# Adaptive-norm transformer block with two feed-forwards and block-gated and differential attention

A Trainium2 kernel in raw Bass, and a series of changes to it. Each change is traced through the code, then its result is given.

Weight blocks arrive by DMA in four `raw` slots; the scalar engine writes their high part to `whi`, the vector engine the remainder to `wlo`, and the tensor engine sums three products per output in `bank`. `s_hi` and `s_lo` count half blocks, and waits name their totals through `half_done(n, t)`, which is 2n + t + 1. After the first feed-forward and the projections, cached keys are turned and scored for the samples, and a prompt loop over c = 0 to 7 interleaves prompt attention with the weighted cache values. Many SBUF buffers share addresses and all eight PSUM banks are reused, so semaphores order each new writer behind the last reader. On the vector engine, `ch.link` makes the queue wait until a step is complete.

## The inputs

The reference program's inputs, by name, type and shape:

~~~text
x_prompt: float32 [1, 256, 1024]
x_sample: float32 [8, 1, 1024]
cache_k_moba: float32 [1, 80, 128, 8, 64]
cache_v_moba: float32 [1, 80, 128, 8, 64]
cache_k_diff: float32 [1, 80, 128, 4, 128]
cache_v_diff: float32 [1, 80, 128, 4, 128]
page_table: int32 [8, 8]
c_prompt: float32 [1, 1024]
c_sample: float32 [8, 1024]
w_ada: float32 [1, 1024, 9216]
b_ada: float32 [1, 9216]
norm_ffn1: float32 [1, 1024]
ffn1_w_gate: float32 [1, 1024, 2816]
ffn1_w_up: float32 [1, 1024, 2816]
ffn1_w_down: float32 [1, 2816, 1024]
norm_mix: float32 [1, 1024]
w_in: float32 [1, 1024, 5120]
qn_moba: float32 [1, 64]
kn_moba: float32 [1, 64]
qn_diff: float32 [1, 64]
kn_diff: float32 [1, 64]
lambda_q1: float32 [1, 64]
lambda_k1: float32 [1, 64]
lambda_q2: float32 [1, 64]
lambda_k2: float32 [1, 64]
subln_diff: float32 [1, 128]
w_branch_moba: float32 [1, 512, 1024]
w_branch_diff: float32 [1, 512, 1024]
w_out: float32 [1, 1024, 1024]
norm_ffn2: float32 [1, 1024]
ffn2_w_gate: float32 [1, 1024, 2816]
ffn2_w_up: float32 [1, 1024, 2816]
ffn2_w_down: float32 [1, 2816, 1024]
~~~

## The kernel

This version passes the check below. Parts that the changes do not touch are left out, as marked.

~~~python
from contextlib import ExitStack
import numpy as np
import concourse.bass as bass
from concourse import mybir
F32 = mybir.dt.float32
F32R = mybir.dt.float32r
I32 = mybir.dt.int32
ALU = mybir.AluOpType
ACT = mybir.ActivationFunctionType
AX = mybir.AxisListType
P = 128
D = 1024
KC = D // P
TP = 256
TS = 8
T = TP + TS
FF = 2816
FC = FF // P
NPAIR = FC // 2
NMOD = 9
PAST = 1024
PAGE = 128
NPG = PAST // PAGE
NPHYS = 80
EPS = 1e-6
LAM_INIT = 0.2
UNIT = 2048
SLOTS = 4
ADAC = NMOD * D // 512
KVS = 3
BIG = 1e30
W_FF1, W_DN1 = 0, 22
W_QKV, W_GATE, W_BR, W_OUT = 34, 46, 54, 58
W_FF2, W_DN2 = 62, 84
ADA_PRO = 4
# ... lines 36 to 46 left out
PLAN = stream_plan()
# ... lines 48 to 59 left out
WHERE, FILLS, BEFORE = slots()
LENT = SLOTS - 1
LENT_LAST = max(n for kind, n, *_ in PLAN if kind == "w" and n < W_GATE and WHERE[(kind, n)] == LENT)
def slot_of(key):
    return WHERE[key]
def landed(key):
    return 16 * FILLS[key]
CW = {}
# ... lines 68 to 75 left out
NCONST = _columns()
def slope_of_row(j):
    return 2.0 ** -(j + 1) if j < 8 else 2.0 ** (-2.0 * ((j - 8) // 2 + 1))
def constants():
    c = np.zeros((P, NCONST), np.float32)
    def put(name, a):
        c[:, CW[name][0]:CW[name][0] + CW[name][1]] = a
# ... lines 83 to 111 left out
class Chain:
    def __init__(self, eng, sem):
        self.eng, self.sem, self.base, self.n = eng, sem, 0, 0
    def link(self, ins):
        ins.then_inc(self.sem, 1)
        self.n += 1
        self.eng.wait_ge(self.sem, self.base + self.n)
    def enter(self, i, first, per):
        self.base, self.n, self.per = self.n + (i - first) * per, 0, per
        self.at = self.base
    def leave(self, before, count):
        assert self.n == self.per
        self.base, self.n = 0, before + count * self.per
def build(nc, A, O):
    ctx = ExitStack()
    with ctx:
        at = [((nc.sbuf_base + 31) // 32) * 32]
        end = nc.sbuf_usable_end
        def place(name, shape, dt=F32, where=None):
            size = int(np.prod(shape[1:])) * 4
            where = where if where is not None else at
            h = nc.alloc_sbuf_tensor_at(name, shape, dt, offset=where[0])
            where[0] = (where[0] + size + 31) // 32 * 32
            assert where[0] <= end, (name, where[0], end)
            return h
        def sem(name):
            return ctx.enter_context(nc.semaphore(name))
        const = place("const", [P, NCONST])
        raw_at = [at[0] + 4 * UNIT * s for s in range(SLOTS)]
        raw = [place(f"raw{s}", [P, UNIT]) for s in range(SLOTS)]
        whi = [place(f"whi{s}", [P, UNIT], F32R) for s in range(2)]
        wlo = [place(f"wlo{s}", [P, UNIT], F32R) for s in range(2)]
        x = place("x", [P, KC, T])
        hhi_at = at[0]
        hhi = place("hhi", [P, KC, T], F32R)
        hlo_at = at[0]
        hlo = place("hlo", [P, KC, T], F32R)
        mod = place("mod", [P, NMOD * KC, 9])
        par = place("par", [P, NROWS])
        adarow = place("adarow", [P, 512])
        csilu = place("csilu", [P, KC, 32])
        work_at = at[0]
        work = place("work", [P, KC, T])
        rstd = place("rstd", [P, 2, T])
        misc = place("misc", [P, 64])
        tmps = place("tmps", [P, 2, TS])
        region = at[0]
        r = [region]
        ahi = place("ahi", [P, FC, T], F32R, r)
# ... lines 161 to 187 left out
        sqb = place("sqb", [P, 2, T], where=r)
        r = [area]
        kTs = [[place(f"kTs{a}{s}", [P, 512], where=r) for s in range(2)] for a in "AB"]
        r = [area]
        prob = place("prob", [P, PAST], where=r)
        b0 = place("b0", [P, P], where=r)
        ecur = place("ecur", [P, P], where=r)
        dcur = place("dcur", [TS, P], where=r)
        plog = [place(f"plog{h}", [P, 384], where=r) for h in range(2)]
        pts_at = r[0]
        r = [area]
        om = place("om", [P, 2, 512], where=r)
        r = [pts_at]
        pts = [place(f"pts{h}", [P, 384], where=r) for h in range(2)]
        ncur = place("ncur", [P, 1], where=r)
        ev0 = place("ev0", [P, P], where=r)
        osq = place("osq", [P, 4, T], where=[hhi_at + 4 * T * 4])
        r = [hlo_at]
        wpad = [place(f"wpad{s}", [P, NPG, 2, 56], where=r) for s in range(2)]
        bank = ctx.enter_context(nc.psum_tensor("bank", [P, 8, 512], F32))
        def C(name, lo=0, hi=None):
            a, w = CW[name]
            return const[:, a + lo:a + (w if hi is None else hi)]
        ident = C("ident")
        s_raw = [sem(f"raw_landed{s}") for s in range(SLOTS)]
        s_rows, s_crow, s_x, s_const = sem("rows_landed"), sem("crow_landed"), sem("x_landed"), sem("const_landed")
        s_const_late = sem("late_const_landed")
        s_hi, s_lo, s_gemm = sem("hi_ready"), sem("lo_ready"), sem("gemm_done")
        s_ada, s_adarow, s_sel, s_mod = sem("ada_multiplied"), sem("adarow_ready"), sem("ada_turned"), sem("mod_ready")
# ... lines 217 to 249 left out
        def km(w):
            return w[0].rearrange("(k p) n -> p k n", p=P)
        def ff_block(w, i):
            return km(w)[:, :, bass.ds(i * 256, 256)]
# ... lines 254 to 268 left out
        def half_view(tensor, key, t):
            n = key[1]
            nk, w = (KC, 256) if W_FF1 <= n < W_DN1 or W_FF2 <= n < W_DN2 else fixed_block(n)[1:]
            return tensor[:, 0:nk * w].rearrange("p (k n) -> p k n", k=nk)[:, :, t * w // 2:(t + 1) * w // 2]
        def half_done(n, t):
            return 2 * n + t + 1
        CACHE_K = (A["cache_k_moba"][0].rearrange("n t h d -> n t (h d)"), A["cache_k_diff"][0].rearrange("n t h d -> n t (h d)"))
        CACHE_V = (A["cache_v_moba"][0].rearrange("n t h d -> n t (h d)"), A["cache_v_diff"][0].rearrange("n t h d -> n t (h d)"))
        def kv_slot(ab, use):
            if use % KVS < KVS - 1:
                return kv[ab][use % KVS]
            return kv_lent[ab]
        def load_half(eng, ab, cache, s, half, use):
            for q in range(4):
                g = 4 * half + q
                page = eng.value_load(A["page_table"][s:s + 1, g:g + 1], min_val=0, max_val=NPHYS - 1)
                eng.dma_start(kv_slot(ab, use)[:, q, :], cache[bass.ds(page, 1)].rearrange("a t d -> (a t) d")).then_inc(s_kv[ab][use % KVS], 16)
        def kv_landed(use):
            return 64 * (use // KVS + 1)
# ... lines 288 to 300 left out
        def chunk_of(ab, g):
            return (g + 2 * ab) % 4
        def turned_chunk(eng, ab, s, g, copy):
            eng.wait_ge(s_kTp[ab], NPG * s + g + 1)
            if NPG * s + g >= 2:
                eng.wait_ge(s_kS[ab], NPG * s + g - 1)
            copy(kTs[ab][g % 2][:, :], bank[:, 2 + 2 * (g % 2) + ab, :]).then_inc(s_kTs[ab], 1)
        def gate(eng, s, func):
            eng.wait_ge(s_gemm, half_done(W_GATE + s, 1))
            b = 2 if s == 7 else 0
            nc.scalar.activation(gT[:, 2 * s:2 * s + 2, :], bank[:, b:b + 2, 0:T], func).then_inc(s_sig, 1)
        @block.sync
        def _(sp):
# ... lines 314 to 323 left out
            def load_ada(c, half, key, shift=0):
                slot_free(key, shift)
                src = A["w_ada"][0].rearrange("(k p) n -> p k n", p=P)[:, 4 * half:4 * half + 4, bass.ds(c * 512, 512)]
                s = slot_of(key)
                sp.dma_start(raw[s][:, :].rearrange("p (k n) -> p k n", k=4), src).then_inc(s_raw[s], 16)
            def load_w(n):
                src, nk, w = fixed_block(n)
                slot_free(("w", n))
                s = slot_of(("w", n))
                sp.dma_start(raw[s][:, 0:nk * w].rearrange("p (k n) -> p k n", k=nk), src).then_inc(s_raw[s], 16)
            def load_ff(w, i, key, shift=0):
                slot_free(key, shift)
                s = slot_of(key)
                sp.dma_start(raw[s][:, :].rearrange("p (k n) -> p k n", k=KC), ff_block(w, i)).then_inc(s_raw[s], 16)
# ... lines 338 to 340 left out
            def ff1_step(i, first, rate):
                d = i - first if rate else 0
                load_ff(gate_w[0], i, ("w", W_FF1 + 2 * first), 2 * d)
                load_ada(ADA_PRO + i, 0, ("ada", ADA_PRO + first, 0), d)
                load_ada(ADA_PRO + i, 1, ("ada", ADA_PRO + first, 1), d)
                load_ff(up_w[0], i, ("w", W_FF1 + 2 * first + 1), 2 * d)
# ... lines 347 to 375 left out
            def ff2_pair(i, key_pair, d):
                load_ff(gate_w[1], i, ("w", W_FF2 + 2 * key_pair), 2 * d)
                load_ff(up_w[1], i, ("w", W_FF2 + 2 * key_pair + 1), 2 * d)
# ... lines 379 to 394 left out
        def _(pool):
            late = CW["dist"][0]
            pool.dma_start(const[:, 0:late], A["consts"][:, 0:late]).then_inc(s_const, 16)
            pool.wait_ge(s_sil, 1)
            pool.dma_start(const[:, late:NCONST], A["consts"][:, late:NCONST]).then_inc(s_const_late, 16)
            pool.wait_ge(s_gemm, half_done(W_QKV - 1, 1))
            for use in range(KVS - 1):
                kv_load(pool, 1, use)
            turned = 0
            for u in range(12):
# ... lines 405 to 415 left out
                srcs = ksts[:, :] if kind == 1 else vtoks[:, f0:f0 + 256]
                pool.dma_start(dst, src).then_inc(s_rowout, 16)
                pool.dma_start(dsts, srcs).then_inc(s_rowout, 16)
            for use in range(KVS - 1, 4 * TS):
                kv_load(pool, 1, use)
        @block.scalar
        def _(a):
# ... lines 423 to 426 left out
            def hi(n, t, key=None, d=0):
                key = key or ("w", n)
                s = slot_of(key)
                a.wait_ge(s_raw[s], landed(key) + 16 * d)
                if not (isinstance(n, int) and n < 2):
                    recut = isinstance(n, int) and n in (W_BR, W_BR + 1, W_OUT, W_OUT + 1)
                    a.wait_ge(s_gemm, half_done(n, 1 if recut else t) - 4)
                nc.scalar.activation(half_view(whi[key[1] % 2], key, t), half_view(raw[s], key, t), ACT.Copy).then_inc(s_hi, 1)
            def ada_row(c):
                a.wait_ge(s_ada, c + 1)
                if not (isinstance(c, int) and c == 0):
                    a.wait_ge(s_sel, c)
                nc.scalar.activation(adarow[:, :], bank[:, 4, :], ACT.Copy).then_inc(s_adarow, 1)
            def squares(cb, ready, count):
                a.wait_ge(ready, count)
                nc.scalar.activation(work[:, 2 * cb:2 * cb + 2, :], x[:, 2 * cb:2 * cb + 2, :], ACT.Square).then_inc(s_sq, 1)
            def root(ap, ready, count, done):
                a.wait_ge(ready, count)
                nc.scalar.activation(ap, ap, ACT.Sqrt).then_inc(done, 1)
            def norm_hi(t):
                sh = 3 * t * KC
                for c in range(KC):
                    a.wait_ge(s_h, KC * t + c + 1)
                    nc.scalar.activation(hhi[:, c, 0:TP], work[:, c, 0:TP], ACT.Identity, bias=mod[:, sh + c, 0:1]).then_inc(s_hhi, 1)
            def silu(i, base, pairs):
                a.wait_ge(s_gemm, half_done(base + 2 * i, 1))
                if not (isinstance(i, int) and i + pairs == 0):
                    a.wait_ge(s_act, pairs + i)
                nc.scalar.activation(sil[:, :, :], bank[:, 0:2, 0:T], ACT.Silu).then_inc(s_sil, 1)
            def act_hi(i, pairs):
                a.wait_ge(s_act, pairs + i + 1)
                nc.scalar.activation(ahi[:, bass.ds(2 * i, 2), :], act[:, :, :], ACT.Copy).then_inc(s_ahi, 1)
            def ff_turn(i, base, pairs, key_i, d, ada):
                k = lambda u: ("w", base + 2 * key_i + u)
                first = isinstance(i, int) and i == 0
                hi(base + 2 * i + 1, 1, k(1), d)
                if ada and not first:
                    ada_row(ADA_PRO + i)
                silu(i, base, pairs)
                if ada and first:
                    ada_row(ADA_PRO + i)
                hi(base + 2 * i + 2, 0, k(2), d)
                hi(base + 2 * i + 2, 1, k(2), d)
                hi(base + 2 * i + 3, 0, k(3), d)
                act_hi(i, pairs)
# ... lines 472 to 491 left out
            def y_out(cb):
                a.wait_ge(s_yT, cb + 1)
                nc.scalar.activation(yst[:, :, cb * 256:cb * 256 + 256], bank[:, 4, :].rearrange("p (a n) -> p a n", a=2), ACT.Copy).then_inc(s_ys, 1)
                nc.scalar.activation(ysts[:, cb * 256:cb * 256 + 256], bank[0:TS, 5, 0:256], ACT.Copy).then_inc(s_ys, 1)
            def down(first, ada):
                for m in range(3, 27 if ada else 24):
# ... lines 498 to 509 left out
            def tokens(w, tk):
# ... lines 511 to 516 left out
                dsts = ksts[:, :] if kind == 1 else vtoks[:, f0:f0 + 256]
                nc.scalar.activation(dst, bank[:, 4, :].rearrange("p (a n) -> p a n", a=2), ACT.Copy).then_inc(s_tok, 1)
                nc.scalar.activation(dsts, bank[0:TS, 5, 0:256], ACT.Copy).then_inc(s_tok, 1)
            nsq = tk = 0
            for u in range(14):
# ... lines 522 to 537 left out
                if kind < 2:
                    dst = (qT, kT)[kind]
                    nc.scalar.activation(dst[:, c0:c0 + 2, :], src, ACT.Copy)
                    if nsq:
                        a.wait_ge(s_nsum, nsq)
                    nc.scalar.activation(sqb[:, :, :], src, ACT.Square).then_inc(s_proj, 1)
                    nsq += 1
                else:
                    nc.scalar.activation(vT[p][:, :, :], src, ACT.Copy).then_inc(s_proj, 1)
            for s in range(TS):
                if s == 0:
# ... lines 549 to 563 left out
            def prompt_exp(c):
                for h in range(2):
                    a.wait_ge(s_plog, 2 * c + h + 1)
                    o = 16 * h + 16
                    nc.scalar.activation(plog[h][:, 0:128], plog[h][:, 0:128], ACT.Exp, bias=stat[:, o + 3:o + 4], accum_out=stat[:, o + 5:o + 6])
                    nc.scalar.activation(plog[h][:, 128:384], plog[h][:, 128:384], ACT.Exp, bias=stat[:, o + 4:o + 5],
                                         accum_out=stat[:, o + 6:o + 7]).then_inc(s_pexp, 1)
            a.wait_ge(s_pT, 1)
            nc.scalar.activation(probT[:, :, :], bank[:, 6:8, :].rearrange("p a (g r) -> p (a g) r", g=4), ACT.Copy).then_inc(s_pTs, 1)
            a.wait_ge(s_pTs, 1)
            a.wait_ge(s_wzero, 1)
            def pad_weights(c):
                if c >= 2:
                    a.wait_ge(s_pv, 4 * (c - 1))
                nc.scalar.activation(wpad[c % 2][:, :, :, 24:32], probT[:, :, :].rearrange("p g (a r) -> p g a r", a=2)[:, :, :, 8 * c:8 * c + 8],
                                     ACT.Copy).then_inc(s_wpad, 1)
            pad_weights(0)
            pad_weights(1)
            a.wait_ge(s_dps, 1)
            nc.scalar.activation(dcur[:, :], bank[0:TS, 3, 0:P], ACT.Copy).then_inc(s_dcur, 1)
            npp = 0
            prompt_exp(0)
            for c in range(KC):
                for h in range(2 if c < 4 else 1):
                    npp += 1
                    a.wait_ge(s_ppT, npp)
                    if c:
                        a.wait_ge(s_po, c)
                    nc.scalar.activation(pts[h][:, :], bank[:, 6 + h, 0:384], ACT.Copy).then_inc(s_pps, 1)
                if c + 1 < KC:
                    prompt_exp(c + 1)
                a.wait_ge(s_po, c + 1)
                ins = nc.scalar.activation(qT[:, c, 0:TP], bank[:, 2, 0:TP], ACT.Copy)
                if c >= 4:
                    ins = nc.scalar.activation(osq[:, c - 4, 0:TP], bank[:, 2, 0:TP], ACT.Square)
                ins.then_inc(s_pout, 1)
                if c + 2 < KC:
                    pad_weights(c + 2)
                if 1 <= c <= 2:
                    hi(W_BR + c - 1, 0)
                    hi(W_BR + c - 1, 1)
            a.wait_ge(s_samp, 1)
            a.wait_ge(s_pout, KC)
            nc.scalar.activation(osq[:, :, TP:T], qT[:, 4:8, TP:T], ACT.Square).then_inc(s_osq, 1)
            nc.scalar.activation(hhi[:, 0:4, :], qT[:, 0:4, :], ACT.Copy).then_inc(s_ohi, 1)
            root(osq[:, :, :], s_ovar, 5, s_orstd)
            a.wait_ge(s_o, 1)
            nc.scalar.activation(hhi[:, 4:8, :], qT[:, 4:8, :], ACT.Copy).then_inc(s_ohi, 1)
            for m in range(4, 10):
                hi(W_BR + m // 2, m % 2)
                if m == 7:
                    nc.scalar.activation(gT[:, 12:16, :], gT[:, 12:16, :], ACT.Sigmoid).then_inc(s_sigend, 1)
            a.wait_ge(s_mix, 1)
            nc.scalar.activation(ahi[:, 0:4, :], gT[:, 0:4, :], ACT.Copy).then_inc(s_ahi, 1)
            hi(W_OUT + 1, 0)
            hi(W_OUT + 1, 1)
            a.wait_ge(s_mix, 2)
            nc.scalar.activation(ahi[:, 4:8, :], gT[:, 4:8, :], ACT.Copy).then_inc(s_ahi, 1)
            for m in range(4, 11):
                if m in (6, 8, 10):
                    squares((m - 6) // 2, s_xup, 5 + (m - 6) // 2)
                hi(W_OUT + m // 2, m % 2)
            squares(3, s_xup, 8)
            root(rstd[:, 0, :], s_var, 3, s_rstd)
            nc.scalar.activation(misc[:, 20:21], misc[:, 21:22], ACT.Silu)
            norm_hi(2)
# ... lines 630 to 637 left out
        def _(v):
            ch = Chain(v, s_vch)
            dve = nc.vector
            def lo(n, t, key=None, d=0):
                key = key or ("w", n)
                s = slot_of(key)
                v.wait_ge(s_raw[s], landed(key) + 16 * d)
                v.wait_ge(s_hi, half_done(n, t))
                dve.tensor_tensor(half_view(wlo[key[1] % 2], key, t), half_view(raw[s], key, t), half_view(whi[key[1] % 2], key, t).bitcast(F32),
                                  ALU.subtract).then_inc(s_lo, 1)
            def mod_add(c):
                v.wait_ge(s_sel, c + 1)
                b = par[:, bass.ds(R_BADA + 4 * c, 4)].unsqueeze(2).broadcast_to([P, 4, 9])
                dve.tensor_tensor(mod[:, bass.ds(4 * c, 4), :], bank[:, 5, 0:36].rearrange("p (t m) -> p t m", t=4), b, ALU.add).then_inc(s_mod, 1)
            def coefficients(t, row):
                m0 = (3 * t + 1) * KC
                gain = par[:, row:row + KC].unsqueeze(2).broadcast_to([P, KC, 9])
                ch.link(dve.scalar_tensor_tensor(out=mod[:, m0:m0 + KC, :], in0=mod[:, m0:m0 + KC, :], scalar=1.0, in1=gain, op0=ALU.add, op1=ALU.mult))
            def variance(t):
                v.wait_ge(s_ssum, t + 1)
                ch.link(dve.tensor_scalar(rstd[:, 0, :], bank[:, 6, 0:T], 1.0 / D, EPS, ALU.mult, ALU.add))
                dve.reciprocal(rstd[:, 0, :], rstd[:, 0, :]).then_inc(s_var, 1)
            def norm_rows(t):
                v.wait_ge(s_rstd, t + 1)
                sh, sc = 3 * t * KC, (3 * t + 1) * KC
                ws = work[:, :, TP:T]
                ch.link(dve.tensor_tensor(ws, x[:, :, TP:T], rstd[:, 0:1, TP:T].broadcast_to([P, KC, TS]), ALU.mult))
                ch.link(dve.tensor_tensor(ws, ws, mod[:, sc:sc + KC, 1:9], ALU.mult))
                ch.link(dve.tensor_tensor(ws, ws, mod[:, sh:sh + KC, 1:9], ALU.add))
                ch.link(dve.tensor_copy(hhi[:, :, TP:T], ws))
                ch.link(dve.tensor_tensor(hlo[:, :, TP:T], ws, hhi[:, :, TP:T].bitcast(F32), ALU.subtract))
                def scaled(c):
                    dve.scalar_tensor_tensor(out=work[:, c, 0:TP], in0=x[:, c, 0:TP], scalar=mod[:, sc + c, 0:1], in1=rstd[:, 0, 0:TP],
                                             op0=ALU.mult, op1=ALU.mult).then_inc(s_h, 1)
                scaled(0)
                for c in range(KC):
                    if c + 1 < KC:
                        scaled(c + 1)
                    v.wait_ge(s_h, KC * t + c + 1)
                    v.wait_ge(s_hhi, KC * t + c + 1)
                    dve.scalar_tensor_tensor(out=hlo[:, c, 0:TP], in0=work[:, c, 0:TP], scalar=mod[:, sh + c, 0:1], in1=hhi[:, c, 0:TP].bitcast(F32),
                                             op0=ALU.add, op1=ALU.subtract).then_inc(s_hlo, 1)
            def act_mul(i, base, pairs):
                v.wait_ge(s_sil, pairs + i + 1)
                v.wait_ge(s_gemm, half_done(base + 2 * i + 1, 1))
                dve.tensor_tensor(act[:, :, :], sil[:, :, :], bank[:, 2:4, 0:T], ALU.mult).then_inc(s_act, 1)
            def act_lo(i, ahis):
                v.wait_ge(s_ahi, ahis + i + 1)
                dve.tensor_tensor(alo[:, bass.ds(2 * i, 2), :], act[:, :, :], ahi[:, bass.ds(2 * i, 2), :].bitcast(F32), ALU.subtract).then_inc(s_alo, 1)
            def ff_turn(i, base, pairs, ahis, key_i, d, ada):
                k = lambda u: ("w", base + 2 * key_i + u)
                lo(base + 2 * i + 1, 1, k(1), d)
                lo(base + 2 * i + 2, 0, k(2), d)
                lo(base + 2 * i + 2, 1, k(2), d)
                lo(base + 2 * i + 3, 0, k(3), d)
                act_mul(i, base, pairs)
                act_lo(i, ahis)
                if ada:
                    mod_add(ADA_PRO + i)
            def x_update(b, m0, gate):
# ... lines 698 to 704 left out
                ch.link(dve.tensor_tensor(tmps[:, :, :], bank[:, b:b + 2, TP:T], mod[:, g:g + 2, 1:9], ALU.mult))
                dve.tensor_tensor(x[:, m0:m0 + 2, TP:T], x[:, m0:m0 + 2, TP:T], tmps[:, :, :], ALU.add).then_inc(s_xup, 1)
            x_update.n = 0
            ch.link(dve.memset(csilu[:, :, :], 0.0))
# ... lines 709 to 712 left out
            v.wait_ge(s_const, 16)
            v.wait_ge(s_zero, 1)
            ch.link(dve.tensor_tensor(misc[:, 0:1], par[:, R_LQ:R_LQ + 1], par[:, R_LK:R_LK + 1], ALU.mult))
            dve.tensor_scalar(misc[:, 2:4], C("half"), misc[:, 0:1], None, ALU.mult).then_inc(s_par, 1)
            ch.link(dve.tensor_scalar(misc[:, 8:9], par[:, R_QNA:R_QNA + 1], 0.125, None, ALU.mult))
            ch.link(dve.tensor_scalar(misc[:, 9:10], par[:, R_QNB:R_QNB + 1], 0.125, None, ALU.mult))
            ch.link(dve.tensor_copy(misc[:, 10:11], par[:, R_KNA:R_KNA + 1]))
            ch.link(dve.tensor_copy(misc[:, 11:12], par[:, R_KNB:R_KNB + 1]))
            ch.link(dve.tensor_scalar(misc[:, 12:13], par[:, R_SUB:R_SUB + 1], 1.0 - LAM_INIT, None, ALU.mult))
            mod_add(0)
            for r2 in range(2):
                v.wait_ge(s_xT, r2 + 1)
                dve.tensor_copy(x[:, 4 * r2:4 * r2 + 4, :], bank[:, 0:4, 0:T]).then_inc(s_xfirst, 1)
            v.wait_ge(s_lamexp, 1)
            ch.link(dve.tensor_tensor(misc[:, 6:7], misc[:, 5:6], misc[:, 4:5], ALU.subtract))
            ch.link(dve.tensor_scalar(misc[:, 6:7], misc[:, 6:7], -LAM_INIT, None, ALU.add))
            ch.link(dve.tensor_scalar(misc[:, 7:8], C("coeflam"), misc[:, 6:7], C("coef1"), ALU.mult, ALU.add))
            variance(0)
            for c in range(1, ADA_PRO):
                mod_add(c)
            v.wait_ge(s_mod, ADA_PRO)
            coefficients(0, R_N1)
            lo(W_FF1, 0)
            norm_rows(0)
            lo(W_FF1, 1)
            lo(W_FF1 + 1, 0)
            ff_turn(0, W_FF1, 0, 0, 0, 0, True)
            with v.Fori(1, NPAIR - 1) as i:
                ff_turn(i, W_FF1, 0, 0, 1, i - 1, True)
            ff_turn(NPAIR - 1, W_FF1, 0, 0, NPAIR - 1, 0, True)
            def down(first, gate, ada):
                for m in range(3, 27 if ada else 24):
                    if ada and m == 4:
                        v.wait_ge(s_mod, 6)
# ... lines 747 to 763 left out
            def head_variance(u):
                v.wait_ge(s_nsum, nk)
                if nk > 1:
                    v.wait_ge(s_qk, nk - 1)
                ch.link(dve.tensor_scalar(rstd[:, :, :], bank[:, 6:8, 0:T], 1.0 / 64, EPS, ALU.mult, ALU.add))
                dve.reciprocal(rstd[:, :, :], rstd[:, :, :]).then_inc(s_nvar, 1)
            def head_norm(u):
                ab, kind, p = u // 6, u % 6 // 2, u % 2
                v.wait_ge(s_nrstd, nk)
                dst = (qT, kT)[kind][:, 4 * ab + 2 * p:4 * ab + 2 * p + 2, :]
                g = 8 + 2 * kind + ab
                dve.scalar_tensor_tensor(out=dst, in0=dst, scalar=misc[:, g:g + 1], in1=rstd[:, :, :], op0=ALU.mult, op1=ALU.mult).then_inc(s_qk, 1)
# ... lines 776 to 790 left out
            def pad_q(s):
                if s >= 2:
                    for ab in range(2):
                        v.wait_ge(s_kS[ab], NPG * (s - 1))
                for h in range(2):
                    ins = dve.tensor_scalar(qpad[s % 2][:, :, 30 + h], qT[:, :, TP + s], C("half", h, h + 1), None, ALU.mult)
                ins.then_inc(s_qpad, 1)
# ... lines 798 to 813 left out
            for s in range(TS):
                for g in range(NPG):
                    if g == 4 and s <= 6:
                        lo(W_GATE + s + 1, 1)
                    turned_chunk(v, 1, s, g, dve.tensor_copy)
                    if g == 2 and 1 <= s < TS - 1:
                        pad_q(s + 1)
                if s < 6:
                    lo(W_GATE + s + 2, 0)
            for ab in range(2):
                v.wait_ge(s_kS[ab], NPG * TS)
            v.wait_ge(s_const_late, 16)
            ch.link(dve.tensor_scalar(b0[:, :], C("distrow"), C("negslope"), None, ALU.mult))
            blk = stat[:, 8:12]
            ch.link(dve.tensor_reduce(blk, bank[:, 6:8, :].rearrange("p a (b n) -> p (a b) n", n=256), AX.X, ALU.add))
            bm = blk.unsqueeze(1).broadcast_to([P, 4, 4])
            bn = blk.unsqueeze(2).broadcast_to([P, 4, 4])
            gt = stat[:, 16:32].rearrange("p (n m) -> p n m", n=4)
            eq = stat[:, 32:48].rearrange("p (n m) -> p n m", n=4)
            ch.link(dve.tensor_tensor(gt, bm, bn, ALU.is_gt))
            ch.link(dve.tensor_tensor(eq, bm, bn, ALU.is_equal))
            ch.link(dve.tensor_tensor(eq, eq, C("tri").rearrange("p (n m) -> p n m", n=4), ALU.mult))
            ch.link(dve.tensor_tensor(gt, gt, eq, ALU.add))
            ch.link(dve.tensor_reduce(stat[:, 12:16], gt, AX.X, ALU.add))
            ch.link(dve.tensor_scalar(stat[:, 12:16], stat[:, 12:16], 2.5, -BIG, ALU.is_gt, ALU.mult))
            ch.link(dve.tensor_scalar(stat[:, 12:16], stat[:, 12:16], C("rowA"), None, ALU.mult))
            pen = stat[:, 12:16].unsqueeze(2).broadcast_to([P, 4, 2])
            ch.link(dve.tensor_tensor(stat[:, 48:56].rearrange("p (b g) -> p b g", b=4), C("pageslope").rearrange("p (b g) -> p b g", b=4), pen, ALU.add))
            for g in range(NPG):
                ins = dve.scalar_tensor_tensor(out=prob[:, 128 * g:128 * g + 128], in0=bank[:, 6 + g // 4, 128 * (g % 4):128 * (g % 4) + 128],
                                               scalar=stat[:, 48 + g:49 + g], in1=b0[:, :], op0=ALU.add, op1=ALU.add)
            ch.link(ins)
            ch.link(dve.tensor_reduce(stat[:, 2:3], prob[:, :], AX.X, ALU.max))
            ch.link(dve.tensor_tensor(stat[:, 2:3], stat[:, 2:3], ncur[:, :], ALU.max))
            dve.tensor_scalar(stat[:, 3:4], stat[:, 2:3], -1.0, None, ALU.mult).then_inc(s_logit, 1)
            v.wait_ge(s_prob, 1)
            ch.link(dve.tensor_tensor(stat[:, 6:7], stat[:, 4:5], stat[:, 5:6], ALU.add))
            ch.link(dve.reciprocal(stat[:, 6:7], stat[:, 6:7]))
            ch.link(dve.tensor_tensor(stat[:, 6:7], stat[:, 6:7], misc[:, 7:8], ALU.mult))
            dve.tensor_scalar(prob[:, :], prob[:, :], stat[:, 6:7], None, ALU.mult).then_inc(s_pscaled, 1)
            ch.link(dve.tensor_tensor(stat[:, 5:6], stat[:, 5:6], stat[:, 6:7], ALU.mult))
            dve.tensor_scalar(ecur[:, :], C("perm"), stat[:, 5:6], None, ALU.mult).then_inc(s_diag, 1)
            v.wait_ge(s_gemm, half_done(W_GATE + 7, 1))
            for buf in range(2):
                ins = dve.memset(wpad[buf][:, :, :, :], 0.0)
            ins.then_inc(s_wzero, 1)
            def prompt_logits(c):
                for h in range(2):
                    j = 2 * c + h
                    v.wait_ge(s_psc, j + 1)
                    o = 16 * h + 16
                    if c:
                        v.wait_ge(s_ppT, min(2 * c, 8) + max(c - 4, 0))
                    ch.link(dve.scalar_tensor_tensor(out=plog[h][:, :], in0=C("dist"), scalar=-slope_of_row(j), in1=bank[:, h, 0:384], op0=ALU.mult, op1=ALU.add))
                    ch.link(dve.tensor_reduce(stat[:, o:o + 3], plog[h][:, :].rearrange("p (a n) -> p a n", n=128), AX.X, ALU.max))
                    ch.link(dve.tensor_tensor(stat[:, o + 1:o + 2], stat[:, o + 1:o + 2], stat[:, o + 2:o + 3], ALU.max))
                    dve.tensor_scalar(stat[:, o + 3:o + 5], stat[:, o:o + 2], -1.0, None, ALU.mult).then_inc(s_plog, 1)
            def o_variance(cols, src, count):
                v.wait_ge(s_osum, count)
                ch.link(dve.tensor_scalar(cols, src, 1.0 / P, EPS, ALU.mult, ALU.add))
                dve.reciprocal(cols, cols).then_inc(s_ovar, 1)
            prompt_logits(0)
            for c in range(KC):
                for h in range(2):
                    j = 2 * c + h
                    o = 16 * h + 16
                    v.wait_ge(s_pexp, j + 1)
                    ch.link(dve.reciprocal(stat[:, o + 8:o + 10], stat[:, o + 5:o + 7]))
                    if c >= 4 and h == 1:
                        ch.link(dve.tensor_scalar(stat[:, o + 8:o + 10], stat[:, o + 8:o + 10], misc[:, 6:7], None, ALU.mult))
# ... lines 884 to 894 left out
                if 1 <= c <= 2:
                    lo(W_BR + c - 1, 0)
                    lo(W_BR + c - 1, 1)
                if c % 4 == 3:
                    v.wait_ge(s_pvd, c // 4 + 1)
                    if c > 3:
                        v.wait_ge(s_ext, c // 4)
                    dve.tensor_tensor(om[:, 0, :], bank[:, 4, :], C("maskA"), ALU.mult)
                    dve.tensor_tensor(om[:, 1, :], bank[:, 5, :], C("maskB"), ALU.mult).then_inc(s_om, 1)
                if c >= 5:
                    o_variance(osq[:, c - 5, 0:TP], bank[:, 7, 0:TP], c - 4)
            o_variance(osq[:, 3, 0:TP], bank[:, 7, 0:TP], 4)
            v.wait_ge(s_ext, 2)
            dve.tensor_copy(qT[:, :, TP:T], bank[:, 3, 0:64].rearrange("p (c s) -> p c s", c=KC)).then_inc(s_samp, 1)
            v.wait_ge(s_pout, KC)
            v.wait_ge(s_ohi, 1)
            dve.tensor_tensor(hlo[:, 0:4, :], qT[:, 0:4, :], hhi[:, 0:4, :].bitcast(F32), ALU.subtract).then_inc(s_olo, 1)
            o_variance(osq[:, :, TP:T], bank[:, 7, TP:TP + 32].rearrange("p (c s) -> p c s", s=TS), 5)
            v.wait_ge(s_orstd, 1)
            dve.scalar_tensor_tensor(out=qT[:, 4:8, :], in0=qT[:, 4:8, :], scalar=misc[:, 12:13], in1=osq[:, :, :], op0=ALU.mult, op1=ALU.mult).then_inc(s_o, 1)
            v.wait_ge(s_ohi, 2)
            v.wait_ge(s_o, 1)
            dve.tensor_tensor(hlo[:, 4:8, :], qT[:, 4:8, :], hhi[:, 4:8, :].bitcast(F32), ALU.subtract).then_inc(s_olo, 1)
            for q in range(4):
                ab, half = q // 2, q % 2
                for m in range(4 + 2 * q, 6 + 2 * q):
                    if m < 10:
                        lo(W_BR + m // 2, m % 2)
                v.wait_ge(s_gemm, half_done(W_BR + q, 1))
                if q == 0:
                    v.wait_ge(s_sig, TS)
                if q == 3:
                    v.wait_ge(s_sigend, 1)
                g = gT[:, 8 * ab + 4 * half:8 * ab + 4 * half + 4, :]
                ins = dve.tensor_tensor(g, bank[:, 4 * half:4 * half + 4, 0:T], g, ALU.mult)
                if ab == 0:
                    ins.then_inc(s_turned_g, 1)
                else:
                    ch.link(ins)
                    ga = gT[:, 4 * half:4 * half + 4, :]
                    dve.tensor_tensor(ga, ga, g, ALU.add).then_inc(s_mix, 1)
            for half in range(2):
                v.wait_ge(s_ahi, NPAIR + half + 1)
# ... lines 938 to 956 left out
        def _(pe):
            mm = nc.tensor.matmul
            def product(b, slot, k, w, col, xh, xl, start, stop):
                wh = whi[slot][:, k * w + col:k * w + col + P]
                wl = wlo[slot][:, k * w + col:k * w + col + P]
                out = bank[:, b, 0:T]
                mm(out, wh, xh, start=start, stop=False)
                mm(out, wh, xl, start=False, stop=False)
                return mm(out, wl, xh, start=False, stop=stop)
            def block_half(b, n, parity, half, xh, xl, nk=KC, w=256, k0=0, first=True, last=True, chunks=None):
                pe.wait_ge(s_lo, half_done(n, half))
                per = w // P // 2
# ... lines 969 to 992 left out
            def norm_sum(t, cb):
                pe.wait_ge(s_sq, 4 * t + cb + 1)
                for c in (2 * cb, 2 * cb + 1):
                    ins = mm(bank[:, 6, 0:T], C("ones"), work[:, c, :], start=(c == 0), stop=(c == KC - 1))
                if cb == 3:
                    ins.then_inc(s_ssum, 1)
# ... lines 999 to 1016 left out
            pe.wait_ge(s_par, 2)
            mm(bank[:, 6, 0:2], C("ones"), misc[:, 2:4], start=True, stop=True).then_inc(s_lamsum, 1)
            for c in range(1, ADA_PRO):
                ada(c)
# ... lines 1021 to 1025 left out
            def ff_gate(i, n, pairs, chunks=None):
                if not (isinstance(i, int) and i + pairs == 0):
                    pe.wait_ge(s_sil, pairs + i)
                for t in range(2):
                    block_half(0, n, 0, t, hhi, hlo, chunks=chunks)
            def ff_up(i, n, pairs):
                if not (isinstance(i, int) and i + pairs == 0):
                    pe.wait_ge(s_act, pairs + i)
                for t in range(2):
                    block_half(2, n, 1, t, hhi, hlo)
# ... lines 1036 to 1131 left out
            pe.wait_ge(s_ecur, 1)
            mm(bank[:, 7, 0:1], ev0[:, :], C("ones", 0, 1), start=True, stop=True).then_inc(s_cur, 1)
            def chunk_turn(s, g):
                for ab in range(2):
# ... lines 1136 to 1179 left out
            def prompt_scores(c):
                for h in range(2):
                    r0, r1 = 64 * h, 64 * h + 64
                    mm(bank[:, h, 0:128], qT[r0:r1, c, 0:128], kT[r0:r1, c, 0:128], start=True, stop=True)
                    mm(bank[:, h, 128:384], qT[r0:r1, c, 128:256], kT[r0:r1, c, 0:256], start=True, stop=True).then_inc(s_psc, 1)
            pe.wait_ge(s_sig, 7)
            prompt_scores(0)
            pe.wait_ge(s_pscaled, 1)
            for g in range(NPG):
                ins = mm(bank[:, 6 + g // 4, P * (g % 4):P * (g % 4) + P], prob[:, P * g:P * g + P], C("perm"), start=True, stop=True)
            ins.then_inc(s_pT, 1)
            pe.wait_ge(s_diag, 1)
            pe.wait_ge(s_sig, TS)
            mm(bank[0:TS, 3, 0:P], C("sel8"), ecur[:, :], start=True, stop=True).then_inc(s_dps, 1)
            def o_sum(c):
                pe.wait_ge(s_pout, c + 1)
                if c > 4:
                    pe.wait_ge(s_ovar, c - 4)
                mm(bank[:, 7, 0:TP], C("ones"), osq[:, c - 4, 0:TP], start=True, stop=True).then_inc(s_osum, 1)
            npp = 0
            pe.wait_ge(s_pTs, 1)
            pe.wait_ge(s_dcur, 1)
            for c in range(KC):
                if c == 4:
                    pe.wait_ge(s_om, 1)
                pe.wait_ge(s_wpad, c + 1)
                w0 = 24 - 8 * (c % 4)
                for half in range(2):
                    for ab in range(2):
                        use = 16 + 2 * c + half
                        pe.wait_ge(s_kv[ab][use % KVS], kv_landed(use))
                        for q in range(4):
                            ins = mm(bank[32 * q:32 * q + 32, 4 + ab, :], wpad[c % 2][:, 4 * half + q, ab, w0:w0 + 32], kv_slot(ab, use)[:, q, :],
                                     start=(half == 0 and c % 4 == 0), stop=(half == 1 and q > 0 and c % 4 == 3))
                        ins.then_inc(s_pv, 1)
# ... lines 1215 to 1225 left out
                        ins = nc.tensor.transpose(bank[:, 6 + h, P * e:P * e + P], plog[h][:, P * e:P * e + P], ident)
                    ins.then_inc(s_ppT, 1)
                    npp += 1
                if c + 1 < KC:
                    pe.wait_ge(s_plog, 2 * c + 2)
                    prompt_scores(c + 1)
                pe.wait_ge(s_pps, npp)
                if c:
                    pe.wait_ge(s_pout, c)
                if c >= 5:
                    o_sum(c - 1)
                for h in range(2 if c < 4 else 1):
                    wd = 64 if c < 4 else 128
                    v0 = P * c + 64 * h
                    out = bank[64 * h:64 * h + wd, 2, :]
                    mm(out[:, 0:TP], vtok[:, 0, v0:v0 + wd], pts[h][:, 0:256], start=True, stop=False)
                    ins = mm(out[:, 128:TP], vtok[:, 1, v0:v0 + wd], pts[h][:, 256:384], start=False, stop=True)
                ins.then_inc(s_po, 1)
                if c % 4 == 3:
                    pe.wait_ge(s_om, c // 4 + 1)
                    for f in range(KC):
                        ins = mm(bank[:, 3, TS * f + c - 3:TS * f + c + 1], om[:, f // 4, P * (f % 4):P * (f % 4) + P], C("sel4"), start=True, stop=True)
                    ins.then_inc(s_ext, 1)
            o_sum(KC - 1)
            pe.wait_ge(s_osq, 1)
            pe.wait_ge(s_ovar, 4)
            mm(bank[:, 7, TP:TP + 32].rearrange("p (c s) -> p c s", s=TS), C("ones"), osq[:, :, TP:T], start=True, stop=True).then_inc(s_osum, 1)
            for q in range(4):
                n = W_BR + q
                ab, half = q // 2, q % 2
                pe.wait_ge(s_olo, ab + 1)
                if q == 1:
                    pe.wait_ge(s_ovar, 5)
                if q >= 2:
                    pe.wait_ge(s_turned_g, q - 1)
                for t in range(2):
                    block_half(4 * half, n, n % 2, t, hhi, hlo, nk=4, w=512, k0=4 * ab)
            for cb in range(4):
                n = W_OUT + cb
                if cb == 0:
                    pe.wait_ge(s_mix, 1)
                if cb >= 2:
# ... lines 1268 to 1282 left out
OUTS = [("y_prompt", (1, TP, D)), ("y_sample", (TS, 1, D)),
# ... lines 1284 to 1287 left out
DIRECT = ["x_prompt", "x_sample", "cache_k_moba", "cache_v_moba", "cache_k_diff", "cache_v_diff", "page_table", "w_ada",
          "ffn1_w_gate", "ffn1_w_up", "ffn1_w_down", "w_in", "w_branch_moba", "w_branch_diff", "w_out",
          "ffn2_w_gate", "ffn2_w_up", "ffn2_w_down"]
def kernel(**inputs):
# ... lines 1292 to 1303 left out
    A = {k: nc.dram_tensor(f"in_{k}", a.shape, mybir.dt.from_np(a.dtype), kind="ExternalInput").ap() for k, a in arrays.items()}
    O = {k: nc.dram_tensor(f"out_{k}", s, F32, kind="ExternalOutput").ap() for k, s in OUTS}
# ... lines 1306 to 1309 left out
~~~

## The check

Each version is built for the chip and then run in the instruction-level simulator with its race detector on. The run must end, and the outputs must be finite and agree with the reference within bounds. A version can fail by a data race (a PSUM bank conflict among them), a semaphore race, a deadlock, NaN or inf, wrong values, a read of memory that it has not written, or a refusal by the build. The simulator fills memory that was never written with NaN and refuses most reads of bytes that still belong to an earlier tile.

## Change 1, to the kernel above

~~~diff
--- before.py
+++ after.py
@@ -142,7 +142,6 @@
         whi = [place(f"whi{s}", [P, UNIT], F32R) for s in range(2)]
         wlo = [place(f"wlo{s}", [P, UNIT], F32R) for s in range(2)]
         x = place("x", [P, KC, T])
-        hhi_at = at[0]
         hhi = place("hhi", [P, KC, T], F32R)
         hlo_at = at[0]
         hlo = place("hlo", [P, KC, T], F32R)
@@ -201,7 +200,8 @@
         pts = [place(f"pts{h}", [P, 384], where=r) for h in range(2)]
         ncur = place("ncur", [P, 1], where=r)
         ev0 = place("ev0", [P, P], where=r)
-        osq = place("osq", [P, 4, T], where=[hhi_at + 4 * T * 4])
+        r = [area]
+        osq = place("osq", [P, 4, T], where=r)
         r = [hlo_at]
         wpad = [place(f"wpad{s}", [P, NPG, 2, 56], where=r) for s in range(2)]
         bank = ctx.enter_context(nc.psum_tensor("bank", [P, 8, 512], F32))
@@ -593,10 +593,7 @@
                 if c + 1 < KC:
                     prompt_exp(c + 1)
                 a.wait_ge(s_po, c + 1)
-                ins = nc.scalar.activation(qT[:, c, 0:TP], bank[:, 2, 0:TP], ACT.Copy)
-                if c >= 4:
-                    ins = nc.scalar.activation(osq[:, c - 4, 0:TP], bank[:, 2, 0:TP], ACT.Square)
-                ins.then_inc(s_pout, 1)
+                nc.scalar.activation(qT[:, c, 0:TP], bank[:, 2, 0:TP], ACT.Copy).then_inc(s_pout, 1)
                 if c + 2 < KC:
                     pad_weights(c + 2)
                 if 1 <= c <= 2:
@@ -604,15 +601,14 @@
                     hi(W_BR + c - 1, 1)
             a.wait_ge(s_samp, 1)
             a.wait_ge(s_pout, KC)
-            nc.scalar.activation(osq[:, :, TP:T], qT[:, 4:8, TP:T], ACT.Square).then_inc(s_osq, 1)
+            nc.scalar.activation(osq[:, :, :], qT[:, 4:8, :], ACT.Square).then_inc(s_osq, 1)
             nc.scalar.activation(hhi[:, 0:4, :], qT[:, 0:4, :], ACT.Copy).then_inc(s_ohi, 1)
-            root(osq[:, :, :], s_ovar, 5, s_orstd)
+            nc.scalar.activation(gT[:, 12:16, :], gT[:, 12:16, :], ACT.Sigmoid).then_inc(s_sigend, 1)
+            root(osq[:, :, :], s_ovar, 1, s_orstd)
             a.wait_ge(s_o, 1)
             nc.scalar.activation(hhi[:, 4:8, :], qT[:, 4:8, :], ACT.Copy).then_inc(s_ohi, 1)
             for m in range(4, 10):
                 hi(W_BR + m // 2, m % 2)
-                if m == 7:
-                    nc.scalar.activation(gT[:, 12:16, :], gT[:, 12:16, :], ACT.Sigmoid).then_inc(s_sigend, 1)
             a.wait_ge(s_mix, 1)
             nc.scalar.activation(ahi[:, 0:4, :], gT[:, 0:4, :], ACT.Copy).then_inc(s_ahi, 1)
             hi(W_OUT + 1, 0)
@@ -868,10 +864,6 @@
                     ch.link(dve.tensor_reduce(stat[:, o:o + 3], plog[h][:, :].rearrange("p (a n) -> p a n", n=128), AX.X, ALU.max))
                     ch.link(dve.tensor_tensor(stat[:, o + 1:o + 2], stat[:, o + 1:o + 2], stat[:, o + 2:o + 3], ALU.max))
                     dve.tensor_scalar(stat[:, o + 3:o + 5], stat[:, o:o + 2], -1.0, None, ALU.mult).then_inc(s_plog, 1)
-            def o_variance(cols, src, count):
-                v.wait_ge(s_osum, count)
-                ch.link(dve.tensor_scalar(cols, src, 1.0 / P, EPS, ALU.mult, ALU.add))
-                dve.reciprocal(cols, cols).then_inc(s_ovar, 1)
             prompt_logits(0)
             for c in range(KC):
                 for h in range(2):
@@ -901,15 +893,14 @@
                         v.wait_ge(s_ext, c // 4)
                     dve.tensor_tensor(om[:, 0, :], bank[:, 4, :], C("maskA"), ALU.mult)
                     dve.tensor_tensor(om[:, 1, :], bank[:, 5, :], C("maskB"), ALU.mult).then_inc(s_om, 1)
-                if c >= 5:
-                    o_variance(osq[:, c - 5, 0:TP], bank[:, 7, 0:TP], c - 4)
-            o_variance(osq[:, 3, 0:TP], bank[:, 7, 0:TP], 4)
             v.wait_ge(s_ext, 2)
             dve.tensor_copy(qT[:, :, TP:T], bank[:, 3, 0:64].rearrange("p (c s) -> p c s", c=KC)).then_inc(s_samp, 1)
             v.wait_ge(s_pout, KC)
             v.wait_ge(s_ohi, 1)
             dve.tensor_tensor(hlo[:, 0:4, :], qT[:, 0:4, :], hhi[:, 0:4, :].bitcast(F32), ALU.subtract).then_inc(s_olo, 1)
-            o_variance(osq[:, :, TP:T], bank[:, 7, TP:TP + 32].rearrange("p (c s) -> p c s", s=TS), 5)
+            v.wait_ge(s_osum, 1)
+            ch.link(dve.tensor_scalar(osq[:, :, :], bank[:, 4:8, 0:T], 1.0 / P, EPS, ALU.mult, ALU.add))
+            dve.reciprocal(osq[:, :, :], osq[:, :, :]).then_inc(s_ovar, 1)
             v.wait_ge(s_orstd, 1)
             dve.scalar_tensor_tensor(out=qT[:, 4:8, :], in0=qT[:, 4:8, :], scalar=misc[:, 12:13], in1=osq[:, :, :], op0=ALU.mult, op1=ALU.mult).then_inc(s_o, 1)
             v.wait_ge(s_ohi, 2)
@@ -1191,11 +1182,6 @@
             pe.wait_ge(s_diag, 1)
             pe.wait_ge(s_sig, TS)
             mm(bank[0:TS, 3, 0:P], C("sel8"), ecur[:, :], start=True, stop=True).then_inc(s_dps, 1)
-            def o_sum(c):
-                pe.wait_ge(s_pout, c + 1)
-                if c > 4:
-                    pe.wait_ge(s_ovar, c - 4)
-                mm(bank[:, 7, 0:TP], C("ones"), osq[:, c - 4, 0:TP], start=True, stop=True).then_inc(s_osum, 1)
             npp = 0
             pe.wait_ge(s_pTs, 1)
             pe.wait_ge(s_dcur, 1)
@@ -1232,8 +1218,6 @@
                 pe.wait_ge(s_pps, npp)
                 if c:
                     pe.wait_ge(s_pout, c)
-                if c >= 5:
-                    o_sum(c - 1)
                 for h in range(2 if c < 4 else 1):
                     wd = 64 if c < 4 else 128
                     v0 = P * c + 64 * h
@@ -1246,16 +1230,16 @@
                     for f in range(KC):
                         ins = mm(bank[:, 3, TS * f + c - 3:TS * f + c + 1], om[:, f // 4, P * (f % 4):P * (f % 4) + P], C("sel4"), start=True, stop=True)
                     ins.then_inc(s_ext, 1)
-            o_sum(KC - 1)
             pe.wait_ge(s_osq, 1)
-            pe.wait_ge(s_ovar, 4)
-            mm(bank[:, 7, TP:TP + 32].rearrange("p (c s) -> p c s", s=TS), C("ones"), osq[:, :, TP:T], start=True, stop=True).then_inc(s_osum, 1)
+            for q in range(4):
+                ins = mm(bank[:, 4 + q, 0:T], C("ones"), osq[:, q, :], start=True, stop=True)
+            ins.then_inc(s_osum, 1)
             for q in range(4):
                 n = W_BR + q
                 ab, half = q // 2, q % 2
                 pe.wait_ge(s_olo, ab + 1)
                 if q == 1:
-                    pe.wait_ge(s_ovar, 5)
+                    pe.wait_ge(s_ovar, 1)
                 if q >= 2:
                     pe.wait_ge(s_turned_g, q - 1)
                 for t in range(2):
~~~

The change places `osq` at `area`, squares all of `qT[:, 4:8, :]` after the prompt loop, sums it into banks 4 to 7 with one variance step, and moves the `gT[:, 12:16, :]` sigmoid earlier. Two things are to be checked: whether every access to `om` and `prob` is finished before `osq` is written, and whether banks 4 to 7 are free for the sums until `s_ovar` reaches 1.

`om` and `prob` both start at `area` and take 4096 bytes per partition. `osq` takes 4 * 264 * 4 = 4224, so it also covers the first 128 bytes of `b0`. Its first write follows `a.wait_ge(s_samp, 1)`, raised after `v.wait_ge(s_ext, 2)`, and `s_ext` reaches 2 on the last `sel4` matmul of c = 7, which reads `om`. The matmuls that read `prob` stand earlier on that queue, and matmuls complete in program order (the Trainium skill, "TensorE: Matmul & The Clock Gate"). The `b0` reads precede `s_logit`, and the reads of `kTs`, which also starts at `area`, precede the write of `b0` by the waits for `s_kS` at `NPG * TS`. All old accesses are over.

Banks 4 and 5 are last read for `om`; at c = 7 the tensor engine awaits `s_om` 2. Banks 6 and 7 are last read by the `pts` copies; `pe.wait_ge(s_pps, npp)` awaits 12. The sums follow both. `ch.link` completes the read of `bank[:, 4:8, 0:T]` before the reciprocal raises `s_ovar`, and the q = 1 product awaits that 1.

The earlier sigmoid follows `a.wait_ge(s_dps, 1)`, which lies behind `pe.wait_ge(s_sig, TS)`, so its gates are written.

Verdict: it passes the check.

Result: the version passed the check.

## Change 2, to the kernel above

~~~diff
--- before.py
+++ after.py
@@ -902,8 +902,8 @@
                     dve.tensor_tensor(om[:, 0, :], bank[:, 4, :], C("maskA"), ALU.mult)
                     dve.tensor_tensor(om[:, 1, :], bank[:, 5, :], C("maskB"), ALU.mult).then_inc(s_om, 1)
                 if c >= 5:
-                    o_variance(osq[:, c - 5, 0:TP], bank[:, 7, 0:TP], c - 4)
-            o_variance(osq[:, 3, 0:TP], bank[:, 7, 0:TP], 4)
+                    o_variance(osq[:, c - 5, 0:TP], bank[:, 3, 128:128 + TP], c - 4)
+            o_variance(osq[:, 3, 0:TP], bank[:, 3, 128:128 + TP], 4)
             v.wait_ge(s_ext, 2)
             dve.tensor_copy(qT[:, :, TP:T], bank[:, 3, 0:64].rearrange("p (c s) -> p c s", c=KC)).then_inc(s_samp, 1)
             v.wait_ge(s_pout, KC)
~~~

The change makes the four prompt `o_variance` calls read `bank[:, 3, 128:128 + TP]` in place of `bank[:, 7, 0:TP]`. Two things are to be checked: whether `bank[:, 3, 128:128 + TP]` holds the sums from `o_sum` when `s_osum` reaches each count, and whether the matmuls into bank 3 that raise `s_ext` are ordered against these reads.

`o_sum` still writes `bank[:, 7, 0:TP]`, and that matmul is what raises `s_osum`: to 1 at c = 5, 2 at c = 6, 3 at c = 7 and 4 after the loop. The changed reads take columns 128 to 383 of bank 3, while the `sel4` matmuls there use columns 0 to 63. So the sums are not in the bytes read and the variances are wrong. That fault shows only after these reads.

At c = 5 and 6 the counts 1 and 2 come behind the `sel4` matmuls of c = 3 on the tensor queue. At c = 7 the vector engine raises `s_om` to 2 and then calls `o_variance` with count 3. `o_sum(6)` gives that 3 ahead of the second `sel4` group, which starts once `pe.wait_ge(s_om, c // 4 + 1)` sees 2. `v.wait_ge(s_ext, 2)` comes only after the loop.

Eight writes to bank 3 and this read are therefore unordered. Disjoint columns do not help: the Trainium skill, "PSUM — Partial Sum Buffer", forbids two engines on one bank and quadrant at once.

Verdict: it fails with a data race.

Result: the version failed with a data race.

~~~text
PsumBankConflict: PSUM bank conflict (core 0): DVE READ(bank) and the earlier PE WRITE(bank) both use PSUM bank 3, partitions 0-31, and nothing orders them: the earlier instruction is PE instruction #3759 and engine DVE is only synchronized with PE instructions through #3750. Two engines may not access one 2048-byte PSUM bank within the same 32-partition quadrant at the same time, reads included and whether or not their bytes overlap (here partitions 0-127 on PE and 0-127 on DVE): the bank is one single-ported RAM per partition and the hardware does not arbitrate. On trn2 the NEFF runs to completion and NRT reports TRAINIUM_NC_ERROR_TYPE_PSUM_COLLISION (NRT_EXEC_COMPLETED_WITH_ERR, code 1004), a colliding read can return corrupted data and a colliding Activation or DVE write is mostly dropped; measured for every pairing of a PE write, an Activation read or write and a DVE read or write in one block, clean across quadrants and across banks. Order the two with a semaphore wait, or put them on different banks. (neuron-cc's scheduler fences such pairs, in a pass concourse does not run; Tile serializes the accesses to each PSUM bank.)
[cut]
~~~

## Change 3, to the kernel above

~~~diff
--- before.py
+++ after.py
@@ -1254,7 +1254,7 @@
                 n = W_BR + q
                 ab, half = q // 2, q % 2
                 pe.wait_ge(s_olo, ab + 1)
-                if q == 1:
+                if q == 0:
                     pe.wait_ge(s_ovar, 5)
                 if q >= 2:
                     pe.wait_ge(s_turned_g, q - 1)
~~~

The change moves the tensor engine's wait for `s_ovar` to reach 5 from the second `W_BR` product, `q == 1`, to the first, `q == 0`. Two things are to be checked: whether `s_ovar` can reach 5 without any result of the `W_BR` products, and whether the `q == 1` writes to bank 7 remain ordered after the last `o_variance` read of that bank.

`s_ovar` rises once per `o_variance`: three times in the loop at c = 5, 6 and 7, once after it, and a fifth time for the sample columns. The fifth awaits `s_osum` 5, raised by the `TP:TP + 32` matmul, which stands ahead of the `W_BR` loop and itself awaits `s_osq` 1 and `s_ovar` 4. Before the fifth call the vector engine awaits `s_ext` 2, `s_pout` 8 and `s_ohi` 1; the scalar engine raises `s_osq` and `s_ohi` from `s_samp` and `s_pout`.

The scalar engine's `hi` calls for `W_BR` and `W_BR + 1` await `s_gemm` at 110 - 4 = 106 and 112 - 4 = 108, counts that the gate blocks up to 53 complete. The `W_BR` products raise it from 109 on, so the count of 5 needs none of them.

The q = 1 product has `half` = 1 and starts at bank 4, so it covers bank 7. Its queue has already passed the wait for 5 at q = 0. In the fifth `o_variance`, `ch.link` completes the bank 7 read before the reciprocal gives that increment, so the writes still follow the read.

Verdict: it passes the check.

Result: the version passed the check.
